# A change to a kernel

A Trainium2 kernel in raw Bass. Each change is traced through the code before it is run; then its result is given, and at the end why.

## The inputs

From the reference program:

~~~python
D_MODEL = 1024
BATCH = 1
SEQ = 256
DEPTH = 2
GRID_W = 64
CTX_LEN = 256
N_BRANCH = 3
BRANCH_W = 1024
Q_BLOCK = 128
EPS = 1e-6
ROPE_BASE = 10000.0
NEG_INF = -1e30
MLA_HEADS = 8
MLA_NOPE = 64
MLA_ROPE = 32
MLA_V = 128
MLA_Q_RANK = 384
MLA_KV_RANK = 256
DIFF_HEADS = 8
DIFF_HD = 64
DIFF_V = 2 * DIFF_HD
SWA_HEADS = 16
SWA_KV_HEADS = 4
SWA_GROUP = SWA_HEADS // SWA_KV_HEADS
SWA_HD = 64
WINDOW = 128
IN_SPLITS = (MLA_Q_RANK, MLA_KV_RANK, MLA_ROPE,
             DIFF_HEADS * 2 * DIFF_HD, DIFF_HEADS * 2 * DIFF_HD, DIFF_HEADS * DIFF_V,
             SWA_HEADS * SWA_HD, SWA_KV_HEADS * SWA_HD, SWA_KV_HEADS * SWA_HD,
             N_BRANCH * BRANCH_W, N_BRANCH * D_MODEL)
D_IN = sum(IN_SPLITS)
DEPTH_2 = 4
N_MIXERS = 3
CHUNK = 128
A_WIDTH = 2 * D_MODEL
A_GROUPS = 8
A_GROUP_DIM = A_WIDTH // A_GROUPS
HEAD_DIM = 128
B_HEADS = D_MODEL // HEAD_DIM
B_PATTERNS = ((128, 1), (512, 4), (2048, 16))
N_B_GROUPS = len(B_PATTERNS)
B_WIDTH = B_HEADS * HEAD_DIM
def setup_inputs(seed=0):
    out = dict(first_inputs(seed))
    for name, value in second_inputs(seed + 1).items():
        if name != "x":
            out[name + "_2"] = value
    return out
def setup_inputs(seed=0):
    import zlib
    import numpy as np
    out = dict(_drawn_inputs(seed))
    spreads = {}
    factors = {'b_mod': 3.304,
     'norm_g': 3.666,
     'mla_q_norm': 8.0,
     'mla_kv_norm': 8.0,
     'diff_subln': 6.383,
     'swa_sink': 8.0,
     'b_q_gain_2': 5.345,
     'b_k_gain_2': 6.35}
    for name, (base, spread) in spreads.items():
        noise = np.random.default_rng([zlib.crc32(name.encode()), seed]).standard_normal(out[name].shape)
        drawn = base * np.exp(spread * noise) if base else spread * noise
        out[name] = __import__('jax').numpy.asarray(drawn.astype(out[name].dtype))
    for name, factor in factors.items():
        out[name] = (out[name] * factor).astype(out[name].dtype)
    return out
~~~

## The kernel

This version passes the check below. Parts that the changes do not touch are left out, as marked.

~~~python
import math
from contextlib import ExitStack
import concourse.bass as bass
import numpy as np
from concourse import mybir
F32 = mybir.dt.float32
F32R = mybir.dt.float32r
ALU = mybir.AluOpType
ACT = mybir.ActivationFunctionType
AX_X = mybir.AxisListType.X
P = 128
D = 1024
KD = D // P
CTX_TILES = (0, 1)
LAT_TILES = (2, 3)
ALL_TILES = CTX_TILES + LAT_TILES
# ... lines 17 to 23 left out
OFF_SQ, OFF_SKV, OFF_Z, OFF_GM = 3744, 4768, 5280, 8352
# ... lines 25 to 32 left out
FIRST_LANDING = (7, 11, 8, 12, 5, 9, 6, 10, 0, 1, 2, 3, 4, 8, 12, 11, 0, 1, 2, 3, 4)
LAG = 3
PV_LAG = LAG + 2
PT_SLOTS = {0: 3, 1: 3, 2: 4}
NM_RING = 32
# ... lines 38 to 49 left out
    VEC[_name] = _at
    _at += _rows
# ... lines 52 to 57 stand in the diff
    def __init__(self, nc, ctx, known):
        self.nc, self.ctx, self.known = nc, ctx, known
        self.sems, self.count, self.seen = {}, {}, {}
    def sem(self, name):
        if name not in self.sems:
            self.sems[name] = self.ctx.enter_context(self.nc.semaphore(name))
        return self.sems[name]
    def up(self, name, key=None):
        self.count[name] = self.count.get(name, 0) + 1
        self.seen[name, key] = (name, self.count[name])
        return self.sem(name), 1
    def same(self, name, key, other):
        self.seen[name, key] = (other, self.count[other])
    def emptying(self, name, key, job):
        self.seen[name, key] = ("emptied", job)
    def at(self, name, key=None):
        if not self.known:
            return self.sem(name), 1
        other, value = self.known[name, key]
        if other == "emptied":
            return self.emptied(value)
        return self.sem(other), value
# ... lines 80 to 85 left out
    def filled(self, key):
        b, n = self.bank(key)
        return self.sem(f"bank{b}_filled"), n
    def emptied(self, key):
        b, n = self.bank(key)
        return self.sem(f"bank{b}_emptied"), n
    def empties(self, key):
        return self.sem(f"bank{self.bank(key)[0]}_emptied"), 1
class Unit:
    def __init__(self, kind, key, tiles, left, src, rows, col, width, **more):
        self.kind, self.key, self.tiles, self.left, self.width = kind, key, tiles, left, width
# ... lines 97 to 99 left out
        self.more = more
        self.at = []
        self.riders = []
        self.pfirst = self.plast = None
def plan():
# ... lines 105 to 107 left out
    def gemm(*args, **more):
        return place(Unit(*args, **more))
    riding = [(sums, m) for sums in (modulation_unit(*lj) for lj in SUMMED) for m in range(D // (P * KT))]
    def place(u):
        u.pfirst = len(to_split)
        for n, chunk in enumerate(u.chunks):
            u.at.append(len(chunks))
            if u.kind != "mod":
                to_split.append(len(chunks))
            chunks.append(chunk)
            if u.key in CARRIERS and n % 2:
                sums, m = riding.pop(0)
                sums.at.append(len(chunks))
                u.riders.append((n, sums, m))
                chunks.append(sums.chunks[m])
        u.plast = len(to_split) - 1
        steps.append(("gemm", u, None))
        if u.riders and u.riders[-1][2] == len(u.riders[-1][1].chunks) - 1:
            steps.append(("modulation",) + u.riders[-1][1].key[1:])
        if u.kind == "rope":
            steps.append(("rotate", u))
        return u
# ... lines 130 to 134 left out
    for l in (0, 1):
        qt = ALL_TILES if l == 0 else LAT_TILES
        w_in = ("w_in", l)
# ... lines 138 to 170 left out
            steps.append(("small",))
        gemm("z", ("z", l, 0, 0), qt, ("h", l), w_in, D, OFF_Z, 512, j=0, l=l, r=0, head=(l, 0, qt))
# ... lines 173 to 181 stand in the diff
                gemm("gm", ("gm", l, r, j), qt, ("h", l), w_in, D, OFF_GM + D * r + 512 * j, 512, j=j,
                     across=l == 0)
            if r == 2:
                steps.append(("gates", l, (0, 1) if l == 0 else (1,)))
            for j in range(2):
                if r == 2 and j == 1:
                    steps.append(("turn_acc", l, qt, 0))
                gemm("branch", ("t", l, r, j), qt, ("y", l, r), ("w_branch", l, r), D, 512 * j, 512, j=j, r=r, l=l,
                     across=l == 0)
# ... lines 191 to 225 left out
            gemm("update", ("o", l, j), qt, ("acc", l), ("w_out", l), D, 512 * j, 512, j=j, l=l, by_tile=renewing)
# ... lines 227 to 229 left out
        kind, j = i % 3, i // 3
# ... lines 231 to 313 left out
def program(nc, dram, out, known):
    ctx = ExitStack()
    with ctx:
        S = Signals(nc, ctx, known)
# ... lines 318 to 320 left out
        def place(name, shape, dt=F32, at=None):
            size = 4 * int(np.prod(shape[1:]))
            where = top[0] if at is None else at
            if at is None:
                top[0] += (size + 31) // 32 * 32
            return nc.alloc_sbuf_tensor_at(name, shape, dt, offset=where)
        X_AT = top[0]
        X = place("x", [P, 4, D])
        H_AT = top[0]
        HH = place("h_high", [P, KD, 512], F32R)
        HL = place("h_low", [P, KD, 512], F32R)
# ... lines 332 to 337 left out
        PTS_AT = top[0]
# ... lines 339 to 341 left out
        R = top[0]
        K16 = 16384
# ... lines 344 to 350 left out
        KL_X = place("k_low_by_x", [P, 8, 512], F32R, at=X_AT)
        Q_PARTS = place("q_parts", [P, 4, 4, 2, P], F32R, at=R + 4 * K16)
        KL_Q = place("k_low_by_q", [P, 16, 256], F32R, at=R)
        KL_Y = place("k_low_by_y", [P, 4, 512], F32R, at=R + 3 * K16)
        KL_ACC = place("k_low_by_acc", [P, 4, 512], F32R, at=R + 4 * K16)
        KL_K = place("k_low_by_k", [P, 4, 512], F32R, at=R + K16 + K16 // 2)
# ... lines 357 to 364 stand in the diff
        YL = place("y_low", [P, KD, 512], F32R, at=R + K16)
        MC = place("mla_c", [P, 4, QR + KVR + ROT], at=R + 3 * K16 + 20480)
        CH = place("c_high", [P, 5, 512], F32R, at=R + 3 * K16)
        CL = place("c_low", [P, 5, 512], F32R, at=R + 3 * K16 + 10240)
        XN = place("x_normed", [P, 4, D], at=R + 3 * K16)
        G = place("g", [P, 4, D], at=R + 2 * K16)
# ... lines 371 to 408 left out
        COND = place("cond", [P, KD, 2])
# ... lines 410 to 423 left out
        RL = place("row_inverse", [P, 2, 2, 16])
# ... lines 425 to 432 left out
        banks = [ctx.enter_context(nc.psum_tensor(f"bank{b}", [P, 512], F32)) for b in range(8)]
# ... lines 434 to 447 left out
        def ps(key):
            return banks[S.bank(key)[0]]
# ... lines 450 to 478 left out
        first = len(FIRST_LANDING)
# ... lines 480 to 519 left out
        def left_all(left, k):
            return (HH[:, k, :], HL[:, k, :]) if left[0] == "h" else (YH[:, k, :], YL[:, k, :])
# ... lines 522 to 528 left out
        def left_ready(left, k, t=None):
# ... lines 530 to 533 left out
            if left[0] == "h" and left[1] == 1:
                return S.at("spare_read", ("turn", "hs", (0 if t in CTX_TILES else 4) + k // 2))
            if left[0] == "h":
                return S.emptied(("turn", "h2", left[1] - 2, k // 2))
            if left[0] == "c":
# ... lines 539 to 544 stand in the diff
                return S.at("acc_split", k)
            if left[0] == "acc":
# ... lines 547 to 581 left out
        def q_scale(u):
            return {"dq": SCALE[1], "sq": SCALE[2]}.get(u.more["name"])
        def chunk_src(c):
            (src, k, kt, col, width) = chunks[c]
            w = dram[src[0]]
# ... lines 587 to 592 stand in the diff
        def _(sp):
            def rows(name, src, at, count, which):
# ... lines 595 to 622 left out
        def _(pool):
            by_key = {u.key: u for u in units}
            def load(dst, src, name):
                pool.dma_start(dst, src).then_inc(S.sem(name), 16)
# ... lines 627 to 662 left out
            def spread_keys(l):
                for b in range(2):
                    pool.wait_ge(*S.at("rope_parted", (("sk", l), b)))
                for part in (KH, KL_K):
                    for m in range(2):
                        own, other = slice(64 * m, 64 * m + 64), slice(64 - 64 * m, 128 - 64 * m)
                        pool.dma_start(part[other, 1:4:2, :],
                                       part[own, 0:4:2, :]).then_inc(S.sem(f"keys_spread{l}"), 16)
# ... lines 671 to 680 left out
            def part_queries(l, qt):
                todo = items(l, 0, qt)
                pool.wait_ge(*S.at("c_normed", (l, "q")))
                for i in range(0, len(todo), 2):
                    t, h = todo[i]
                    q = QT[0:MQ, h:h + 2, P * t:P * t + P]
                    high, low = q_pair(i)
# ... lines 688 to 690 left out
                    nc.gpsimd.tensor_copy(high, q).then_inc(*S.up("q_high", (l, i)))
                    pool.wait_ge(*S.at("q_high", (l, i)))
                    nc.gpsimd.tensor_tensor(low, q, high.bitcast(F32), ALU.subtract).then_inc(*S.up("q_parted", (l, i)))
            def sliding(l, qt):
                for t in qt:
                    for g in range(2):
                        hs = slice(8 * g, 8 * g + 8)
                        first = 8 * (2 * (t - qt[0]) + g) % NM_RING
# ... lines 699 to 701 left out
                        nc.gpsimd.tensor_tensor(ES[:, t % 2, hs], SINK[:, l, hs], NM[:, first:first + 8, 0],
                                                ALU.add).then_inc(*S.up("sink_moved", (l, t, g)))
            def load_window(l, qt):
                for t in qt:
# ... lines 706 to 711 stand in the diff
            rows("kv_norm", dram["mla_kv_norm"].rearrange("l (k p) -> (l k) p", p=P), VEC["kv_norm"], 4, 0)
            rows("subln", dram["diff_subln"], VEC["subln"], 2, 0)
# ... lines 714 to 742 left out
            for m in range(2):
                pool.wait_ge(*S.filled(("s", 0, 1, ALL_TILES[-1], DH - 1, m)))
            pool.wait_ge(S.sem("acc_saved"), 16)
            load(ACC_T[:, :, :].rearrange("p k n -> p (k n)"), acc_spill, "acc_back")
            load_window(0, ALL_TILES)
# ... lines 748 to 750 left out
                rotate(("sq", 0, j))
# ... lines 752 to 757 stand in the diff
            spread_rotated(1)
# ... lines 759 to 767 left out
                rotate(("sq", 1, j))
# ... lines 769 to 774 stand in the diff
                    load(BGROW[:, n, g, :], dram[name][0, g:g + 1, 0:ROT].to_broadcast([P, ROT]), "b_mask_landed")
            load(FNORM[:, :], dram["final_norm"].unsqueeze(0).to_broadcast([P, D]), "b_mask_landed")
            def load_spatial(j):
                load(WS[:, :, :], dram["a_w_s_2"][j].rearrange("g i j -> i g j"), "spatial_landed")
            def load_gain(j):
                load(GAIN[:, :], dram["a_v_gain_2"][j:j + 1, :].to_broadcast([P, 2048]), "gain_landed")
            pool.wait_ge(*S.filled(("turn", "acc", 1, KD - 1)))
# ... lines 782 to 795 left out
        def _(pe):
# ... lines 797 to 820 left out
            def gemm_by_tile(u):
                step = 0
                for t in u.tiles:
                    b = take("wide", (u.key, t))
                    for n, (src, k0, kt, col, width) in enumerate(u.chunks):
# ... lines 826 to 832 left out
                        for kk in range(kt):
                            k = k0 + kk
                            once(left_ready(u.left, k, t))
                            high, low = left_high_low(u.left, k, t)
# ... lines 837 to 847 left out
            def gemm_by_side(u):
                open_banks = {}
                step = 0
                for side in (CTX_TILES, LAT_TILES):
                    for n, (src, k0, kt, col, width) in enumerate(u.chunks):
# ... lines 853 to 859 left out
                        for t in side:
# ... lines 861 to 863 left out
                            for kk in range(kt):
                                k = k0 + kk
                                once(left_ready(u.left, k, t))
                                high, low = left_high_low(u.left, k, t)
# ... lines 868 to 878 left out
            def gemm(u, turned):
# ... lines 880 to 906 left out
                for n, (src, k0, kt, col, width) in enumerate(u.chunks):
# ... lines 908 to 914 left out
                    if u.more.get("tail") and n in (1, 2):
                        l, r, qt = u.more["tail"]
                        done = len(items(l, r, qt))
                        if n == 1:
                            attend(l, r, qt, done, done + LAG)
# ... lines 920 to 926 stand in the diff
                    for t in u.tiles:
                        if n == 0:
                            open_banks[t] = take(u.more.get("pool", "wide"), (u.key, t))
                        b = open_banks[t]
                        for kk in range(kt):
                            k = k0 + kk
                            once(left_ready(u.left, k, t))
# ... lines 934 to 941 stand in the diff
                                mm = pe.matmul(o, wl, high, start=False, stop=(k == u.kt - 1))
                                continue
                            wh, wl = WH[:, slot, kk, 0:width], WL[:, slot, kk, 0:width]
                            pe.matmul(o, high, wh, start=(k == 0), stop=False)
                            pe.matmul(o, high, wl, start=False, stop=False)
                            mm = pe.matmul(o, low, wh, start=False, stop=(k == u.kt - 1))
# ... lines 948 to 957 left out
            def gemm_turned(u):
# ... lines 959 to 961 left out
                for n, (src, k0, kt, col, width) in enumerate(u.chunks):
# ... lines 963 to 967 left out
                    for b in range(last + 1):
# ... lines 969 to 972 left out
                        for kk in range(kt):
# ... lines 974 to 976 left out
                            high, low = HH[:, k, a:512], HL[:, k, a:512]
# ... lines 978 to 987 left out
            def keys_and_values(u):
# ... lines 989 to 1003 left out
                for side, tiles in (("ctx", CTX_TILES), ("lat", LAT_TILES)):
                    b = take("wide", (u.key, side))
                    for t in tiles:
                        o = banks[b][:, 256 * (t % 2):256 * (t % 2) + 256]
                        for k in range(u.kt):
                            high, low = left_high_low(u.left, k, t)
# ... lines 1010 to 1036 left out
            def turn(key, parts, pool="turn", after=()):
                for event in after:
                    once(S.at(*event))
                b = take(pool, key)
                for src, col in parts:
                    p, m = src.shape
                    mm = pe.transpose(banks[b][0:m, col:col + p], src, IDENT[0:p, 0:p])
                mm.then_inc(*fills(b))
# ... lines 1045 to 1108 left out
                          [(("turn", "c", l, k), [(MC[:, t, P * k:P * k + P], P * t) for t in tiles], "turn4",
                            [("c_normed", (l, part))]) for k in C_PIECES[part]])
                if part == "kv":
                    rot = slice(QR + KVR - NOPE, QR + KVR + ROT)
                    turn_late(3, [(("turn", "rot", l), [(MC[:, t, rot], P * t) for t in tiles], "turn4",
                                   [("k_rot", l)])])
# ... lines 1115 to 1141 left out
            def attend(l, r, qt, start=FIRST, stop=None):
                todo = items(l, r, qt)
                width = VALUE[r]
                for i in range(start, stop or len(todo)):
                    if r == 0 and i % 2 == 0 and i < len(todo):
                        for n in (i, i + 1):
# ... lines 1148 to 1151 left out
                            high, low = (part[:, n % 2, :] for part in q_pair(n))
# ... lines 1153 to 1155 left out
                            pe.matmul(banks[b][:, 0:nk], high, kl, start=False, stop=True).then_inc(*fills(b))
# ... lines 1157 to 1180 left out
                    if r == 2 and i % 2 == 0 and PV_LAG < i < len(todo):
                        pair_values(l, todo, i - PV_LAG - 1)
                    if LAG <= i < len(todo) + LAG:
                        t, h = todo[i - LAG]
                        pe.wait_ge(*S.at("probs", (l, r, t, h)))
                        pr = probs_at(r, i - LAG)
# ... lines 1187 to 1194 stand in the diff
                        g, gn = h // GROUP[r], h % GROUP[r]
                        if gn == 0:
# ... lines 1197 to 1212 left out
            def pair_values(l, todo, n):
# ... lines 1214 to 1230 left out
                    for m in range(2):
                        S.same("pt_used", (l, 2, n + m), f"bank{b}_filled")
# ... lines 1233 to 1247 stand in the diff
            def turn_acc(l, qt, half):
                if l == 0:
# ... lines 1250 to 1387 left out
        def _(act):
            prepared = [0]
# ... lines 1390 to 1396 stand in the diff
                tables[0] += 1
# ... lines 1398 to 1401 left out
            def prepare(upto):
                while prepared[0] < min(upto, len(to_split)):
                    n = prepared[0]
                    c = to_split[n]
                    _, _, kt, _, width = chunks[c]
                    raw, landed = landing(c)
                    act.wait_ge(*landed)
                    act.wait_ge(*S.at("w_used", to_split[n - PART_SLOTS] if n >= PART_SLOTS else last_in_part[n]))
                    nc.scalar.activation(WH[:, n % PART_SLOTS, 0:kt, 0:width], raw[:, 0:kt, 0:width],
                                         ACT.Copy).then_inc(*S.up("w_high", c))
                    prepared[0] += 1
            def take_spare():
                n = spares[0]
                spares[0] += 1
                if n >= 2:
                    act.wait_ge(*S.nth("spare_read", n - 1))
                return spare(n)
            def gemm(u, turned):
                if turned and turns_inside(u):
                    prepare(u.plast + PART_SLOTS - 1)
                    turn_qk(turned)
                    turned = None
                if u.kind == "mod":
                    if u.key[2] == 3:
                        prepare(1)
                    take_modulation(u.key)
                    if u.key[2] == 3:
                        prepare(2)
                    return
# ... lines 1431 to 1436 stand in the diff
                for n, t in enumerate(u.tiles):
                    take_out(u, t)
                    if turned:
                        turn_piece(turned, n)
                if turned:
                    for n in range(len(u.tiles), len(turned.tiles)):
                        turn_piece(turned, n)
                if u.key in before_norm:
                    prepare(u.plast + PART_SLOTS + 1)
                if u.key[0] == "z" and u.key[2:] == (0, 0):
                    load_table(ACT.Exp)
# ... lines 1448 to 1475 left out
            def take_modulation(key):
# ... lines 1477 to 1480 left out
                nc.scalar.copy(MODROW[0:98, :], ps((key, 0))[0:98, 0:256]).then_inc(*S.empties((key, 0)))
# ... lines 1482 to 1488 left out
            def take_out(u, t):
                w = u.width
                for key in ((u.key, t),):
# ... lines 1492 to 1515 left out
                    if u.kind == "mla_c":
                        off = u.more["off"]
                        nc.scalar.copy(MC[:, t, off:off + w], src[:, 0:w]).then_inc(*S.empties(key))
                    elif u.kind == "mla_q":
                        st = stage(stage_no[key])
                        nc.scalar.copy(st[:, 0:w], src[:, 0:w]).then_inc(*S.empties(key))
                        if t in CTX_TILES:
                            S.emptying("staged", key, key)
                    elif u.kind == "mla_kv":
                        j = u.more["j"]
                        if t == "keys":
# ... lines 1527 to 1529 left out
                            last.then_inc(*S.up("turned_high", key))
                            continue
                        nc.scalar.copy(V[:, 0:2, 256 * j:256 * j + 256],
                                       src.rearrange("p (t f) -> p t f", t=2)).then_inc(*S.empties(key))
                    elif u.kind == "value":
                        j = u.more["j"]
                        nc.scalar.copy(V[:, t, 512 * j:512 * j + w], src[:, 0:w]).then_inc(*S.empties(key))
                    elif u.kind == "z" and u.key[2:] == (0, 0):
# ... lines 1538 to 1544 stand in the diff
                    elif u.kind == "a_v":
                        j = u.more["j"]
                        nc.scalar.activation(VV[:, t - 2, 512 * j:512 * j + 512], src[:, :], ACT.Identity,
                                             **x_scale(u, t)).then_inc(*S.up("a_v_out", key))
                        nc.scalar.activation(take_spare(), src[:, :], ACT.Square,
# ... lines 1550 to 1569 left out
                    elif u.kind == "b_z":
                        j = u.more["j"]
                        nc.scalar.activation(YB[:, t - 2, 512 * j:512 * j + 512], src[:, :],
                                             ACT.Sigmoid, **x_scale(u, t)).then_inc(*S.up("b_sigmoid", key))
# ... lines 1574 to 1577 left out
                    elif u.kind == "c_z":
                        j = u.more["j"]
                        nc.scalar.activation(YC[:, t - 2, 512 * j:512 * j + 512], src[:, :],
                                             ACT.Sigmoid, **x_scale(u, t)).then_inc(*S.up("c_sigmoid", key))
            def vectors():
                for n, (dst, rows) in enumerate(((VCOL, NVEC), (VCOL2, NVEC2))):
                    act.wait_ge(*S.filled(("vec", n)))
                    nc.scalar.copy(dst[:, :], ps(("vec", n))[:, 0:rows]).then_inc(*S.empties(("vec", n)))
            def condition():
# ... lines 1587 to 1589 left out
                nc.scalar.activation(SIGC[:, :, :], src, ACT.Sigmoid).then_inc(*S.empties("cond"))
# ... lines 1591 to 1691 left out
            def high(key, dst, src, scale=None):
# ... lines 1693 to 1698 left out
            def turn_h2(i, half):
                if not half:
                    prepare(by_key[last_unit[i]].pfirst + 2 + PART_SLOTS)
                for k in (4 * half, 4 * half + 2):
# ... lines 1703 to 1708 left out
                    last.then_inc(*S.up("turned_high", key))
                if half:
                    prepare(by_key[first_unit[i]].pfirst + 2 + PART_SLOTS)
            def mla_norm(l, part, tiles):
# ... lines 1713 to 1720 left out
                act.wait_ge(*S.at("c_variance", (l, part)))
                nc.scalar.activation(STAT[:, 1, at + tiles[0]:at + 4], STAT[:, 1, at + tiles[0]:at + 4],
                                     ACT.Sqrt).then_inc(*S.up("c_deviation", (l, part)))
# ... lines 1724 to 1731 left out
                    high(("turn", "rot", l), KH[NOPE:MQ, 0, :], ps(("turn", "rot", l))[NOPE:MQ, :])
# ... lines 1733 to 1751 left out
            def attend(l, r, qt, start=FIRST, stop=None):
# ... lines 1753 to 1756 left out
                for i in range(start, stop or len(todo) + (LAG if r < 2 else PV_LAG + 1)):
# ... lines 1758 to 1781 left out
                    if r == 2 and i % 8 == 2 and i > 8:
                        tt, hh = todo[i - LAG]
                        hs = slice(hh - 7, hh + 1)
                        act.wait_ge(*S.at("sink_moved", (l, tt, hh // 8)))
                        nc.scalar.activation(ES[:, tt % 2, hs], ES[:, tt % 2, hs],
                                             ACT.Exp).then_inc(*S.up("sink_exp", (l, tt, hh // 8)))
                    if r < 2 and LAG <= i < len(todo) + LAG and (r == 1 or (i - LAG) % 2):
                        turned(l, r, todo, i - LAG)
            def turned(l, r, todo, n):
# ... lines 1791 to 1795 left out
                act.wait_ge(*S.filled(key))
# ... lines 1797 to 1808 stand in the diff
                for t in tiles:
# ... lines 1810 to 1820 left out
            def turn_y(l, r, qt):
                a = P * qt[0]
                for k in range(KD):
                    if k == 4:
# ... lines 1825 to 1830 stand in the diff
                    prepare(by_key[("t", l, 2, 1)].pfirst + 1 + PART_SLOTS)
                a = P * qt[0]
                for k in range(4 * half, 4 * half + 4):
                    key = ("turn", "acc", l, k)
                    if l == 0:
                        act.wait_ge(*S.at("acc_summed", (0, 2, k % 4, half)))
                        nc.scalar.activation(AH_G[:, k, :], ACC_T[:, k, :],
                                             ACT.Copy).then_inc(*S.up("turned_high", key))
# ... lines 1839 to 1850 left out
            def gates(l, kinds):
                for s in kinds:
                    for j in range(2):
                        key = ("gate", l, s, j)
                        act.wait_ge(*S.filled(key))
                        nc.scalar.copy(gate(l, s, j), halves(ps(key)[:, :])).then_inc(*S.empties(key))
# ... lines 1857 to 1868 left out
            def a_split(i, t):
                act.wait_ge(*S.at("a_v_normed", (i, t)))
                nc.scalar.activation(VVH[:, t - 2, :], VV[:, t - 2, :], ACT.Copy).then_inc(*S.up("a_v_high", (i, t)))
            def a_mix(i, j):
                pass
            def turn_wide(i, q):
                for h in range(2):
                    k = 4 * q + 2 * h
                    key = ("turn", "wide", i, k // 2)
                    if i == 2:
# ... lines 1879 to 1883 left out
                        last.then_inc(*S.up("turned_high", key))
# ... lines 1885 to 1940 left out
        def _(dve):
# ... lines 1942 to 1950 left out
            def prepare(upto):
                while prepared[0] < min(upto, len(to_split)):
                    c = to_split[prepared[0]]
                    _, _, kt, _, width = chunks[c]
                    dve.wait_ge(*S.at("w_high", c))
                    s = prepared[0] % PART_SLOTS
                    raw, _ = landing(c)
                    if prepared[0] < PART_SLOTS:
                        dve.wait_ge(*S.at("w_used", last_in_part[PART_SLOTS + prepared[0]]))
                    v.tensor_tensor(WL[:, s, 0:kt, 0:width], raw[:, 0:kt, 0:width],
                                    WH[:, s, 0:kt, 0:width].bitcast(F32), ALU.subtract).then_inc(*S.up("w_low", c))
                    prepared[0] += 1
                    if c in carried:
                        add_modulation(*carried[c])
            def add_modulation(c, sums, m):
# ... lines 1966 to 1977 left out
                for kk in range(KT):
                    k = KT * m + kk
                    for s in sides:
                        part, scale = mod_sums(l, j)[:, s, :], COND[:, k, s:s + 1]
# ... lines 1982 to 1991 left out
            def low(key, dst, src, hi, scale=None):
                dve.wait_ge(*S.at("turned_high", key))
# ... lines 1994 to 1999 left out
            def gemm(u, turned):
                if turned and turns_inside(u):
                    prepare(u.plast + PART_SLOTS - 1)
                    turn_qk(turned)
                    turned = None
                if u.kind == "mod":
                    return
                if u.key == ("o", 0, 1):
                    renew(u)
                    return
                prepare(u.plast + (1 if u.key[0] == "sv" else PART_SLOTS))
                if u.kind == "rope":
                    return
                for n, t in enumerate(u.tiles):
                    take_out(u, t)
                    if turned:
                        turn_piece(turned, n)
                if turned:
                    for n in range(len(u.tiles), len(turned.tiles)):
                        turn_piece(turned, n)
                if u.key in before_norm:
                    prepare(u.plast + PART_SLOTS + 1)
# ... lines 2022 to 2043 left out
            def take_out(u, t):
                for key in ((u.key, t),):
# ... lines 2046 to 2049 left out
                    if kind == "mla_kv":
                        if t == "keys":
                            l = u.more["l"]
                            dve.wait_ge(*S.at("turned_high", key))
# ... lines 2054 to 2074 left out
                    elif kind in ("z", "a_z"):
                        sg = spare(spares[0])
# ... lines 2077 to 2089 stand in the diff
                            y = U[:, t - 2, cols]
                            name, k2 = "wide_gated", (u.more["i"], t, j)
                        if kind == "z" and u.more["r"] == 1:
# ... lines 2093 to 2331 left out
            def split_h(which):
# ... lines 2333 to 2346 left out
                for k in which:
# ... lines 2348 to 2352 left out
                    dve.wait_ge(*S.at("turned_high", key))
                    v.tensor_tensor(HL[:, k, :], spare(spares[0] + k - which[0]), HH[:, k, :].bitcast(F32),
                                    ALU.subtract).then_inc(*S.up("spare_read", key))
# ... lines 2356 to 2358 left out
            def turn_h2(i, half):
                if not half:
                    prepare(by_key[last_unit[i]].pfirst + 2 + PART_SLOTS)
                for k in (4 * half, 4 * half + 2):
                    key = ("turn", "h2", i, k // 2)
                    dve.wait_ge(*S.at("turned_high", key))
# ... lines 2365 to 2372 left out
            def mla_norm(l, part, tiles):
                _, cols, at = C_PART[part]
                a, b = at + tiles[0], at + 4
                dve.wait_ge(*S.at("c_squares", (l, part)))
                v.tensor_scalar(STAT[:, 1, a:b], STAT[:, 0, a:b], 1.0 / (cols.stop - cols.start), EPS, ALU.mult,
                                ALU.add).then_inc(*S.up("c_variance", (l, part)))
                dve.wait_ge(*S.at("c_deviation", (l, part)))
# ... lines 2380 to 2382 left out
                ins.then_inc(*S.up("c_normed", (l, part)))
# ... lines 2384 to 2426 left out
                attend(l, r, qt, 0, FIRST)
# ... lines 2428 to 2434 stand in the diff
                        t, h = todo[i]
# ... lines 2436 to 2452 left out
                    if r != 1 and LAG <= i < len(todo) + LAG and (i - LAG) % 2 == 0:
# ... lines 2454 to 2456 left out
                        nk = P * len(key_tiles(t))
                        if n >= PT_SLOTS[r]:
# ... lines 2459 to 2465 stand in the diff
                    combine(l, stop - 1, *todo[stop - 1])
# ... lines 2467 to 2475 left out
            def outputs(l, r, t, g):
                n = GROUP[r]
# ... lines 2478 to 2494 stand in the diff
                        f = slice(w * h, w * h + w)
                        ins = v.scalar_tensor_tensor(out=Y[:, t, f], in0=src[:, h, :], scalar=RL[:, t % 2, 0, h:h + 1],
                                                     in1=ACC[:, t, f], op0=ALU.mult, op1=ALU.mult)
                    ins.then_inc(*S.empties(key))
                    S.emptying("y_gated", (l, 0, t, 0), key)
# ... lines 2500 to 2511 left out
            def head_norm(l, qt):
                a = 8 * qt[0]
                v.tensor_scalar(STAT[:, 1, a:32], STAT[:, 0, a:32], 1.0 / P, EPS, ALU.mult,
                                ALU.add).then_inc(*S.up("head_variance", l))
# ... lines 2516 to 2527 stand in the diff
            def turn_acc(l, qt, half):
# ... lines 2529 to 2531 left out
                for k in range(4 * half, 4 * half + 4):
                    key = ("turn", "acc", l, k)
                    if l == 0:
                        dve.wait_ge(*S.at("turned_high", key))
                        v.tensor_tensor(AL[:, k, :], ACC_T[:, k, :], AH_G[:, k, :].bitcast(F32),
                                        ALU.subtract).then_inc(*S.up("acc_split", k))
# ... lines 2538 to 2573 left out
            def a_split(i, t):
                dve.wait_ge(*S.at("a_v_high", (i, t)))
                v.tensor_tensor(VVL[:, t - 2, :], VV[:, t - 2, :], VVH[:, t - 2, :].bitcast(F32),
                                ALU.subtract).then_inc(*S.up("a_v_split", (i, t)))
# ... lines 2578 to 2588 left out
            def turn_wide(i, q):
                for h in range(2):
                    k = 4 * q + 2 * h
                    key = ("turn", "wide", i, k // 2)
                    if i == 2:
                        dve.wait_ge(*S.at("turned_high", key))
# ... lines 2595 to 2624 left out
            def b_attend():
                todo = [(t, h) for t in LAT_TILES for h in range(BH)]
                for i in range(FIRST, len(todo) + B_LAG + 3):
                    if i == 8:
                        prepare(by_key[("x2", 1, 0)].pfirst + PART_SLOTS)
                    if i < len(todo):
                        t, h = todo[i]
                        if i >= 4:
                            tt, hh = todo[i - 4]
                            dve.wait_ge(*S.filled(("bpt", tt, hh, 1 if tt == 3 else 0)))
                        b_maximum(i, t, h)
                    if i >= B_LAG + 3 and todo[i - B_LAG - 3][1] % 4 == 3:
                        t, g = todo[i - B_LAG - 3][0], todo[i - B_LAG - 3][1] // 4
                        hs = slice(4 * g, 4 * g + 4)
# ... lines 2639 to 2730 left out
~~~

## The check

Each version is built for the chip and then run in the instruction-level simulator with its race detector on. The run must end, and the outputs must be finite and agree with the reference within bounds. A version can fail by a data race, a semaphore race, a deadlock, NaN or inf, wrong values, a read of memory that it has not written, or a refusal by the build. The simulator fills memory that was never written with NaN and refuses most reads of bytes that still belong to an earlier tile. The race detector takes semaphore waits and drains, with what follows from them, as order. Queue order serves between TensorE's matmuls and transposes, except in the row-tile case below; on another engine it does not order a compute instruction's write after an earlier compute instruction's read, whatever the distance. It also counts as data races, when nothing orders them, two engines on one PSUM bank and 32-partition quadrant, reads included; two matmuls from different row tiles of one tiling mode into one bank and quadrant; and two Pool instructions in which different Q7 cores both read or both write the same 16 partitions, the cores being counted from each operand's start partition. A wait on an engine's compute instruction covers its earlier compute instructions. Most reads of SBUF or PSUM bytes last written under another tensor's name are refused, padding included.

## Change 1, to the kernel above

~~~diff
--- before.py
+++ after.py
@@ -52,6 +52,8 @@
 NVEC = _at
 VEC2 = {"b_s": 0, "c_scale": 16, "b_q": 32, "b_k": 35}
 NVEC2 = 38
+def z_blocks(l, r, qt):
+    return range(4) if r == 2 else qt
 def summed_sides(l, j):
     return (1,) if l and j > 3 else (0, 1)
 class Signals:
@@ -173,9 +175,10 @@
         with_turn(pend.pop(0))
         def finish(r):
             if r:
-                gemm("z", ("z", l, r, 0), qt, ("h", l), w_in, D, OFF_Z + D * r, 512, j=0, l=l, r=r, tail=(l, r, qt))
-            gemm("z", ("z", l, r, 1), qt, ("h", l), w_in, D, OFF_Z + D * r + 512, 512, j=1, l=l, r=r,
-                 tail=None if r else (l, r, qt))
+                gemm("z", ("z", l, r, 0), z_blocks(l, r, qt), ("h", l), w_in, D, OFF_Z + D * r, 512, j=0, l=l, r=r,
+                     tail=(l, r, qt), across=r == 2, first=P * qt[0])
+            gemm("z", ("z", l, r, 1), z_blocks(l, r, qt), ("h", l), w_in, D, OFF_Z + D * r + 512, 512, j=1, l=l, r=r,
+                 tail=None if r else (l, r, qt), across=r == 2, first=P * qt[0])
             for j in range(2):
                 if j == 1:
                     steps.append(("turn_y", l, r, qt))
@@ -357,8 +360,11 @@
         V = place("v", [P, 4, D], at=R + 2 * K16)
         WINDOW = V[:, 0:2, 256:768]
         PTS_V = V[:, 2, 256:768]
-        OUT_V = V[:, 3, 256:768]
+        RECIP = place("row_inverses", [P, 2, 8, 4], at=R + 2 * K16 + 4 * (3 * D + 256))
+        RECIP_T = place("row_inverses_turned", [64, P], at=R + 2 * K16 + 4 * (3 * D + 320))
         Y = place("y", [P, 4, D], at=R + 3 * K16)
+        YT = place("y_turned", [P, KD, 512], at=R + 3 * K16)
+        RB = {0: place("row_inverses_by_x", [P, KD, 512], at=X_AT), 1: place("row_inverses_lat", [P, KD, 256], at=X_AT)}
         ACC = place("acc", [P, 4, D], at=R + 4 * K16)
         ACC_T = place("acc_turned", [P, KD, 512], at=R + 4 * K16)
         YH = place("y_high", [P, KD, 512], F32R, at=R)
@@ -539,6 +545,8 @@
                 return S.emptied(("turn", "c", left[1], k))
             if left[0] == "ckv":
                 return S.emptied(("turn", "c", left[1], 3 + k))
+            if left[0] == "y" and left[2] == 2:
+                return S.at("y_parted", (left[1], k))
             if left[0] == "y":
                 return S.emptied(("turn", "y", left[1], left[2], k))
             if left[0] == "acc" and left[1] == 0:
@@ -587,6 +595,7 @@
             for i in src[1:]:
                 w = w[i]
             return w[P * k:P * (k + kt), col:col + width].rearrange("(k p) n -> p k n", p=P)
+        inverses = nc.dram_tensor("row_inverses_kept", [2, 64 * P], F32, kind="Internal").ap()
         acc_spill = nc.dram_tensor("acc_spill", [P, 4 * D], F32, kind="Internal").ap()
         block = ctx.enter_context(nc.Block())
         @block.sync
@@ -706,6 +715,15 @@
                     for j in range(2):
                         pool.wait_ge(*S.emptied((("t", l, 1, j), t)))
                 load(WINDOW, dram["k_swa_mask"].rearrange("t p f -> p t f"), "window_landed")
+            def spread_inverses(l, qt):
+                pool.wait_ge(*S.emptied(("inverses", l)))
+                load(inverses[l].rearrange("(n q) -> n q", q=P), RECIP_T[:, :], f"inverses_kept{l}")
+                pool.wait_ge(S.sem(f"inverses_kept{l}"), 16)
+                kept = inverses[l].rearrange("(m k t q) -> m k t q", m=2, k=KD, t=4)
+                for m in range(2):
+                    load(RB[l][64 * m:64 * m + 64, :, :].rearrange("p k (t q) -> p k t q", q=P),
+                         kept[m:m + 1, :, qt[0]:4, :].to_broadcast([64, KD, len(qt), P]), f"inverses_landed{l}")
+                pool.wait_ge(*S.at("y_scaled", (l, KD - 1)))
             rows("b_mod", dram["b_mod"].rearrange("l (k p) -> (l k) p", p=P), VEC["b_mod"], 48, 0)
             rows("norm_g", dram["norm_g"].rearrange("l (k p) -> (l k) p", p=P), VEC["norm_g"], 16, 0)
             rows("q_norm", dram["mla_q_norm"].rearrange("l (k p) -> (l k) p", p=P), VEC["q_norm"], 6, 0)
@@ -752,6 +770,7 @@
             sliding(0, ALL_TILES)
             for h in (SH - 2, SH - 1):
                 pool.wait_ge(*S.filled(("s", 0, 2, ALL_TILES[-1], h, 0)))
+            spread_inverses(0, ALL_TILES)
             for t in ALL_TILES:
                 x = dram["ctx"] if t in CTX_TILES else dram["x"]
                 load(X[:, t, :], x[0, P * (t % 2):P * (t % 2) + P, :], f"x{t}_back")
@@ -769,6 +788,7 @@
             sliding(1, LAT_TILES)
             for h in (SH - 2, SH - 1):
                 pool.wait_ge(*S.filled(("s", 1, 2, LAT_TILES[-1], h, 0)))
+            spread_inverses(1, LAT_TILES)
             load(BMASK[:, :, :], dram["k_b_mask"].rearrange("g p f -> p g f"), "b_mask_landed")
             for n, name in enumerate(("b_q_gain_2", "b_k_gain_2")):
                 for g in range(NBG):
@@ -920,7 +940,7 @@
                         else:
                             attend(l, r, qt, done + LAG, done + PV_LAG)
                     if u.more.get("tail") and n == 3 and u.more["r"] == 2:
-                        turn_out(u.more["l"], u.more["tail"][2][-1], 1)
+                        turn_inverses(u.more["l"])
                     c = u.at[n]
                     pe.wait_ge(*S.at("w_low", c))
                     slot = part_of[c] % PART_SLOTS
@@ -934,8 +954,10 @@
                             high, low = left_high_low(u.left, k, t)
                             o = banks[b][:, 0:width]
                             if u.more.get("across"):
-                                high, low = left_all(u.left, k)
+                                a = u.more.get("first", 0)
+                                high, low = (part[:, a:512] for part in left_all(u.left, k))
                                 block = slice(P * t, P * t + P)
+                                o = banks[b][:, a:512]
                                 wh, wl = WH[:, slot, kk, block], WL[:, slot, kk, block]
                                 pe.matmul(o, wh, high, start=(k == 0), stop=False)
                                 pe.matmul(o, wh, low, start=False, stop=False)
@@ -1187,8 +1209,6 @@
                         turn(("pt", l, r, t, h), [(pr[:, P * n:P * n + P], P * n) for n in range(len(key_tiles(t)))])
                     if r == 2 and i % 2 == 0 and i >= len(todo):
                         pair_values(l, todo, i - PV_LAG - 1)
-                    if r == 2 and i % 8 == 7 and i > 8:
-                        turn_out(l, todo[i - PV_LAG - 3][0], todo[i - PV_LAG - 3][1] // 8)
                     if r < 2 and i >= PV_LAG:
                         n_item = i - PV_LAG
                         t, h = todo[n_item]
@@ -1233,15 +1253,15 @@
                 else:
                     mm.then_inc(*S.up("pt_used", (l, 2, n)))
                     S.same("pt_used", (l, 2, n + 1), "pt_used")
-            def turn_out(l, t, g):
-                pe.wait_ge(*S.at("out_saved", (l, t, g)))
-                turn(("o", l, 2, t, g), [(OUT_V[:, P * q:P * q + P], P * q) for q in range(4)], "back")
+            def turn_inverses(l):
+                turn(("inverses", l), [(RECIP[:, :, :, :].rearrange("p m k t -> p (m k t)"), 0)], "back",
+                     [("inverted", (l, LAT_TILES[-1], 1))])
             def head_squares(l, tiles):
                 pass
             def head_norm(l, qt):
                 pass
             def turn_y(l, r, qt):
-                for half in range(2):
+                for half in range(2) if r < 2 else ():
                     turn_late(1 + half, [(("turn", "y", l, r, k), [(Y[:, t, P * k:P * k + P], P * t) for t in qt],
                                           "turn4", [("y_gated", (l, r, t, half)) for t in qt])
                                          for k in range(4 * half, 4 * half + 4)])
@@ -1390,7 +1410,6 @@
             spares = [0]
             known_rstd = set()
             mods = []
-            outs = []
             tables = [0]
             def load_table(func):
                 n = tables[0]
@@ -1431,6 +1450,11 @@
                 if u.key == ("o", 0, 1):
                     renew(u)
                     return
+                if u.key[0] == "z" and u.key[2:] == (2, 0):
+                    prepare(u.plast + 2)
+                    key = ("inverses", u.key[1])
+                    act.wait_ge(*S.filled(key))
+                    nc.scalar.copy(RECIP_T[:, :], ps(key)[0:64, 0:P]).then_inc(*S.empties(key))
                 prepare(u.plast + (1 if u.key[0] == "sv" else PART_SLOTS))
                 if u.kind == "rope":
                     return
@@ -1538,7 +1562,8 @@
                         nc.scalar.activation(ACC[:, t, 0:512], src[:, :],
                                              ACT.Sigmoid).then_inc(*S.up("z_sigmoid", key))
                     elif u.kind in ("z", "a_z"):
-                        nc.scalar.activation(take_spare(), src[:, :], ACT.Sigmoid,
+                        a = u.more.get("first", 0) if u.more.get("across") else 0
+                        nc.scalar.activation(take_spare()[:, a:512], src[:, a:512], ACT.Sigmoid,
                                              **x_scale(u, t)).then_inc(*S.up("spare_written", key))
                     elif u.kind == "gm":
                         nc.scalar.activation(gated_sum(u, t)[1], src[:, :], ACT.Sigmoid).then_inc(*S.empties(key))
@@ -1797,12 +1822,10 @@
                 nc.scalar.copy(turned_at(r, n)[:, 0:nk], ps(key)[:, 0:nk]).then_inc(*S.empties(key))
             def save_out(l, t, h):
                 key = ("ot", l, t, h // 8)
-                if outs:
-                    act.wait_ge(*S.filled(("o",) + outs[-1]))
-                outs.append((l, 2, t, h // 8))
+                k = 4 * (h // 8)
                 act.wait_ge(*S.filled(key))
-                nc.scalar.copy(OUT_V, ps(key)[:, :]).then_inc(*S.empties(key))
-                S.emptying("out_saved", (l, t, h // 8), key)
+                nc.scalar.copy(YT[:, k:k + 4, P * t:P * t + P],
+                               ps(key)[:, :].rearrange("p (k q) -> p k q", k=4)).then_inc(*S.empties(key))
             def head_squares(l, tiles):
                 if tiles == LAT_TILES[-1:]:
                     prepare(by_key[("z", l, 1, 0)].pfirst + 1 + PART_SLOTS)
@@ -1825,6 +1848,11 @@
                         prepare(by_key[("gm", l, r, 1)].pfirst + 1 + PART_SLOTS)
                     key = ("turn", "y", l, r, k)
                     col = VEC["subln"] + l
+                    if r == 2:
+                        act.wait_ge(*S.at("y_scaled", (l, k)))
+                        nc.scalar.activation(YH[:, k, a:512], YT[:, k, a:512],
+                                             ACT.Copy).then_inc(*S.up("turned_high", key))
+                        continue
                     high(key, YH[:, k, a:512], ps(key)[:, a:512], scale=VCOL[:, col:col + 1] if r == 1 else None)
             def turn_acc(l, qt, half):
                 if half == 0:
@@ -2077,13 +2105,21 @@
                         spares[0] += 1
                         dve.wait_ge(*S.at("spare_written", key))
                         if kind == "z":
-                            ins = v.tensor_tensor(sg, sg, src[:, :], ALU.mult)
+                            a = u.more["first"] if u.more.get("across") else 0
+                            sg = sg[:, a:512]
+                            ins = v.tensor_tensor(sg, sg, src[:, a:512], ALU.mult)
                         else:
                             ins = v.scalar_tensor_tensor(out=sg, in0=src[:, :], scalar=RSTD[:, t - 2:t - 1], in1=sg,
                                                          op0=ALU.mult, op1=ALU.mult)
                         ins.then_inc(*S.empties(key))
                         dve.wait_ge(*S.emptied(key))
-                        if kind == "z":
+                        if kind == "z" and u.more["r"] == 2:
+                            l = u.more["l"]
+                            for tt in ALL_TILES if l == 0 else LAT_TILES:
+                                dve.wait_ge(*S.emptied(("ot", l, tt, j)))
+                            y = YT[:, 4 * j + t, a:512]
+                            name, k2 = "y_gated", (l, 2, t, j)
+                        elif kind == "z":
                             y = Y[:, t, cols]
                             name, k2 = "y_gated", (u.more["l"], u.more["r"], t, j)
                         else:
@@ -2428,7 +2464,7 @@
             def attend(l, r, qt, start=FIRST, stop=None):
                 todo = items(l, r, qt)
                 last_in_group = lambda n: todo[n][1] % GROUP[r] == GROUP[r] - 1
-                for i in range(start, stop or len(todo) + PV_LAG + (2 if r < 2 else 5)):
+                for i in range(start, stop or len(todo) + PV_LAG + (2 if r < 2 else 0)):
                     if i == (len(todo) // 2 + 2 if l and r < 2 else len(todo)):
                         prepare(by_key[("z", l, r, 0 if r else 1)].pfirst + PART_SLOTS)
                     if i < len(todo):
@@ -2459,7 +2495,7 @@
                             dve.wait_ge(*S.at("pt_used", (l, r, n - PT_SLOTS[r])))
                         dve.wait_ge(*S.filled(key))
                         v.tensor_copy(turned_at(r, n)[:, 0:nk], ps(key)[:, 0:nk]).then_inc(*S.empties(key))
-                    n = i - PV_LAG - (2 if r < 2 else 5)
+                    n = i - PV_LAG - (2 if r < 2 else 0)
                     if n >= 0 and last_in_group(n):
                         outputs(l, r, todo[n][0], todo[n][1] // GROUP[r])
                 if r == 1 and stop == len(todo):
@@ -2478,17 +2514,17 @@
                 hs = slice(n * g, n * g + n)
                 key = ("o", l, r, t, g)
                 w = VALUE[r]
-                if r != 2:
-                    dve.wait_ge(*S.filled(key))
                 sums = LS[:, t % 2, 0, hs]
                 if r == 2:
                     dve.wait_ge(*S.at("sink_exp", (l, t, g)))
                     link(v.tensor_tensor(RL[:, t % 2, 1, hs], sums, ES[:, t % 2, hs], ALU.add))
                     S.same("sink_added", (l, t, g), "vector_step")
-                    sums = RL[:, t % 2, 1, hs]
+                    v.reciprocal(RECIP[:, :, 4 * g:4 * g + 4, t].rearrange("p m k -> p k m"),
+                                 RL[:, t % 2, 1, hs].rearrange("p (k m) -> p k m", m=2)
+                                 ).then_inc(*S.up("inverted", (l, t, g)))
+                    return
+                dve.wait_ge(*S.filled(key))
                 link(v.reciprocal(RL[:, t % 2, 0, hs], sums))
-                if r == 2:
-                    dve.wait_ge(*S.filled(key))
                 src = ps(key)[:, :].rearrange("p (h f) -> p h f", h=n)
                 if (r, g) == (0, 0):
                     for h in range(n):
@@ -2516,12 +2552,26 @@
                 dve.wait_ge(*S.at("head_deviation", l))
                 link(v.reciprocal(STAT[:, 2, a:32], STAT[:, 1, a:32]))
                 prepare(by_key[("z", l, 1, 0)].pfirst + 2 + PART_SLOTS)
+            def scale_y(l, k, a):
+                dve.wait_ge(*S.at("y_gated", (l, 2, k % 4, k // 4)))
+                v.tensor_tensor(YT[:, k, a:512], YT[:, k, a:512], RB[l][:, k, :],
+                                ALU.mult).then_inc(*S.up("y_scaled", (l, k)))
             def turn_y(l, r, qt):
                 a = P * qt[0]
+                if r == 2:
+                    dve.wait_ge(S.sem(f"inverses_landed{l}"), 32)
+                    scale_y(l, 0, a)
                 for k in range(KD):
                     if k == 4:
                         prepare(by_key[("gm", l, r, 1)].pfirst + 1 + PART_SLOTS)
                     key = ("turn", "y", l, r, k)
+                    if r == 2:
+                        if k + 1 < KD:
+                            scale_y(l, k + 1, a)
+                        dve.wait_ge(*S.at("turned_high", key))
+                        v.tensor_tensor(YL[:, k, a:512], YT[:, k, a:512], YH[:, k, a:512].bitcast(F32),
+                                        ALU.subtract).then_inc(*S.up("y_parted", (l, k)))
+                        continue
                     col = VEC["subln"] + l
                     low(key, YL[:, k, a:512], ps(key)[:, a:512], YH[:, k, a:512],
                         scale=VCOL[:, col:col + 1] if r == 1 else None)
~~~

### Trace

1. The hunks in order.
- `z_blocks`: r == 2 gives range(4), otherwise qt.
- Plan: the z units of r = 2 become `across`, with `first=P*qt[0]`.
- Placement: `OUT_V` goes. `RECIP` [P,2,8,4] and `RECIP_T` [64,P] lie in V's bytes, `YT` in Y's, `RB` at X_AT.
- `left_ready` for y with r = 2 becomes `y_parted`.
- DRAM `inverses` [2, 8192] is added.
- Pool: `spread_inverses`, called once per layer.
- PE: `turn_inverses` at n == 3 replaces `turn_out`; the across matmul is cut to a:512; turn_y issues nothing for r = 2.
- ACT: copies the turned inverses, takes a sigmoid on a:512, `save_out` writes YT, turn_y makes YH.
- DVE: gating into YT, attend without its 5-step tail, `RECIP` written in `outputs`, `scale_y` and YL.

2. Layout of YT. `save_out` stores `ps(key)` as k,q into `YT[:, k:k+4, P*t:P*t+P]`, with k = 0 or 4. A bank holds 4 blocks of 128 tokens, with a head pair on the partitions. Feature 128k+64m+d has head 2k+m. The z block t of unit j is `wh[block]` with start column 512j+128t, so it is feature block 4j+t, and it goes to `YT[:, 4*j + t, a:512]`. The indices agree. For l = 1, a = 256, and o is `banks[b][:, 256:512]` against high cut to 256:512; both are 256 wide. The gm and branch units have no `first`, so a = 0 for them, and their o of 512 columns is the old width.

3. Is YT written while Y is still read? The turns of ("y", l, 1, k) are read by PE. ACT's turn_y for r = 1 waits for each of those banks to be filled before attention r = 2 reaches its save_out, in step order, so PE's reads are complete. `Y[:, t, cols]` of r = 1 was written by DVE, and PE waited on `y_gated` for it. That closes the printed side.

4. Inverse values. `outputs` for r = 2 waits for `sink_exp`, and `link` carries the sum. The old code put a reciprocal on the same `sums` behind the same link, so the read-after-write is ordered if link waits; its body is left out. `RECIP[:, :, 4g:4g+4, t]` as p k m takes RL's 8 heads as (k m): head 2k+m lands at m,k. For g = 1, k is 4..7. Shapes are [P,4,2] on both sides.

5. Does the shorter attend loop still cover all groups? Its end is len+PV_LAG, and n = i-PV_LAG reaches len-1. For l = 0 there are 64 items, so n = 7, 15, ..., 63 give 8 groups. For l = 1 there are 32 items and 4 groups, with t = 2, 3 and g = 0, 1. `("inverted", (l, 3, 1))` is the last one in both layers, and DVE completion of it covers the earlier ones. The wait suffices.

6. Can the turn deadlock? PE issues it at n == 3 of ("z", l, 2, 0), before `w_low` of chunk 3. ACT first prepares up to plast+2, so chunk 3 is already split by ACT. That preparation needs only slots freed by earlier chunks. It then waits for the filled inverses. DVE's reciprocals come in attend, before its z step. No cycle shows. The four wide banks per unit for l = 1 equal the count used for l = 0.

7. Pool DMA chain. It waits for the ACT copy, stores 64 rows of 128, waits for 16, then makes two loads into RB on one semaphore, and DVE waits for 32, the total. `kept[m:m+1, :, qt[0]:4, :]` has row n = 32m+4k+t, which is RECIP's flattened order. RB covers X's bytes. KL_X readers on PE precede the inverses' turn, whose completion ACT awaited. X is reloaded after `y_scaled` 7. For l = 1, RB takes 8 KiB, which is X tiles 0 and 1 only, leaving the latent tiles alone. Closed on the printed lines.

8. DVE and ACT at turn_y. `scale_y` waits for `y_gated` of (k%4, k//4), ACT waits for `y_scaled`, DVE waits for `turned_high`, and `y_parted` releases PE. The one-ahead scale_y(k+1) touches another k. These close.

9. Who writes every byte that `turn_inverses` reads? It transposes `RECIP[:, :, :, :]`, 64 columns with t = 0..3 for each m,k. The only writer is the reciprocal in `outputs`, at column t. For l = 0, t runs 0..3 and all 64 columns are written after V's values. For l = 1, `items` runs over LAT_TILES, so only t = 2, 3 are written: offsets 2,3,6,7,... of the 64. Offsets 0,1,4,5,... are not.

10. Do layer 0's values still stand there under the name RECIP? RECIP starts at R+2*K16+4*(3*1024+256), which is `V[:, 3, 256]`, and it ends at column 320. In layer 1, V is refilled: `V[:, t, 512*j:512*j + w]` for the diff values, 8 heads of 128 = 1024 columns, and latent tile 3 is a key tile. With j = 0 that covers columns 0:512 of tile 3 and thus all of RECIP's bytes, under the name "v". The sliding values later touch only 256 columns. The unit's tile list is left out, but layer 1 cannot attend to tile 3 without those values.

11. Could a new line clear them? RECIP is a new name, so every use stands in the diff: the placement, the reciprocal, the transpose. No memset is among them. Hence the layer-1 transpose reads 32 of its 64 columns per partition from bytes last written under another tensor's name. The rows of RECIP_T for t = 0, 1 are never loaded in layer 1 (`qt[0]:4`), so the numbers would be harmless, but the check refuses most reads of another tensor's bytes.

12. RECIP_T at column 320 of tile 3 is written whole, [64,P], before its store, so it has no such gap. `take_spare()[:, a:512]` is written and read over the same columns.

13. Weighing: the orders traced hold as far as printed. The layer-1 read of RECIP's context columns occurs on every schedule, and nothing found earlier fails. The forecast is a refused read of another tensor's bytes at `turn_inverses(1)`.

Verdict before the run: it reads memory that it has not written, or goes out of bounds (chance of passing: 10 in 100).

### Result

The version failed with a data race.

~~~text
RaceCondition: Single-core race (core 0)
WRITE(g_86) without proper synchronization with prior op READ(row_inverses_turned_73) that updates inverses_kept1 to 16, but this WRITE only waited on inverses_kept1 >= 0. The prior op is SDMA packets on SWDGE queue 0 (qPoolDynamic) engines 0,1,2,3,4,5,6,7,8,9,10,11,12,13,14,15 (#54 on engine 0).
Prior Instruction I-2152 :  PL DMACopy wait:S[bank7_emptied]>=52 out=[dt.float32@row_inverses_kept_set+8192:[[128, 64], [1, 128]]] in=[dt.float32@row_inverses_turned_73_set:[[128, 64], [1, 128]]] queue=qPoolDynamic mode=Copy oob_is_err=True cce_op=AluOpType.bypass single_packet=False ant_dge_precooked=False  update:S[inverses_kept1]+=16
Current Instruction I-19535 : ACT Activation wait:S[bank2_filled]>=107 out=[dt.float32@g_86_set+3072:[[4096, 128], [1, 512]]] in=[dt.float32@bank2_set:[[512, 128], [1, 512]], 0, 1, 0] func=ActivationFunctionType.Sigmoid  update:S[bank2_emptied]++1
~~~

## Trying a fix

The prior operation is Pool's store of `RECIP_T` for layer 1, which adds 16 to `inverses_kept1`. The current one is ACT's Sigmoid into `G` from element 3072, 512 columns: likely tile 3 of ("gm", 1, 2, 0).
`RECIP_T` spans columns 3072+320 to 3072+448 from the same base, inside that write. `finish` puts gm j = 0 before `turn_y`; only there does ACT wait for `y_scaled`, which follows Pool's wait for 16. The change's placement set this off; step 7 missed it.
The bytes must survive until `turn_y`. Columns 512 to 640 of tile 3 lay in `OUT_V` and, in layer 1, meet `G` only at j = 1, so the placement suffices without a new wait.
The read of steps 9 to 11 is unreported; layer 1 also fills those columns.

~~~diff
--- before.py
+++ after.py
@@ -362,5 +362,5 @@
         PTS_V = V[:, 2, 256:768]
         RECIP = place("row_inverses", [P, 2, 8, 4], at=R + 2 * K16 + 4 * (3 * D + 256))
-        RECIP_T = place("row_inverses_turned", [64, P], at=R + 2 * K16 + 4 * (3 * D + 320))
+        RECIP_T = place("row_inverses_turned", [64, P], at=R + 2 * K16 + 4 * (3 * D + 512))
         Y = place("y", [P, 4, D], at=R + 3 * K16)
         YT = place("y_turned", [P, KD, 512], at=R + 3 * K16)
@@ -2520,4 +2520,7 @@
                     link(v.tensor_tensor(RL[:, t % 2, 1, hs], sums, ES[:, t % 2, hs], ALU.add))
                     S.same("sink_added", (l, t, g), "vector_step")
+                    if l:
+                        v.reciprocal(RECIP[:, :, 4 * g:4 * g + 4, t - 2].rearrange("p m k -> p k m"),
+                                     RL[:, t % 2, 1, hs].rearrange("p (k m) -> p k m", m=2))
                     v.reciprocal(RECIP[:, :, 4 * g:4 * g + 4, t].rearrange("p m k -> p k m"),
                                  RL[:, t % 2, 1, hs].rearrange("p (k m) -> p k m", m=2)
~~~

Before ACT reaches gm j = 1, its wait for `y_scaled` follows DVE's wait for the loads and thus Pool's wait for the store. The new range ends at column 640, inside the old `OUT_V`. The added reciprocals fill columns 0 and 1 in layer 1 with finite values that no load uses, and the event `inverted` covers them. The left-out layout of layer 0's gates and of the spares is the remaining risk, and a hidden later fault another. Chance of passing: 77 in 100.

The patched version passed the check.

The run confirms that the placement ends the reported race by giving the bytes a next writer whose waits follow the store; the patch was not run on a chip. The patch cures the fault without a new wait and gives up no part of the change. "The bytes must survive until `turn_y`" is too long: they must survive until the store has read them. The added reciprocals were not run alone and are not proven to be needed.

## Why change 1 failed

The rule comes from the message and from the page "DMA: Bandwidth & Descriptors" of the Trainium skill: only the full completion count shows that a DMA is done, so a compute engine that writes over its source must have waits or drains from which that DMA's completion follows. ACT's bank wait does not lead there, since nothing printed makes the gm matmuls of j = 0 wait for the store. Before the change `OUT_V` lay over these columns, but its reader was PE, whose own later bank-filled signal covered the read.

A chip is exposed too: a late store would send sigmoid values as row inverses (not run). The rest of the z work of r = 2 stands between ACT's copy and that write, but it is no order between the store and the write.

The trace in hindsight. Step 7 went wrong: it ends "Closed on the printed lines", having followed the DMA chain without asking who overwrites its source next. Step 12 is right that `RECIP_T` is written whole before its store, but it checked only who writes the bytes first. Step 13 repeats the error of step 7 when it says that nothing found earlier fails. Both stopped short of the printed `G = place("g", [P, 4, D], at=R + 2 * K16)`.

Steps 9 to 11 and the verdict forecast a refused read of RECIP's columns for t = 0, 1 in layer 1. The failing run reported no such refusal, although the store in its message comes after ACT's copy of that transpose; neither message nor printed code says why. The patched version fills those columns, so its pass does not test the forecast. Step 11's remark that rows for t = 0, 1 are not loaded in layer 1 is right.

To carry over. When a DMA reads a scratch buffer, as here where it takes TensorE's place, list every tensor placed over its bytes and check that the waits of the next compute engine to write there lead back to that DMA's full completion count. A later bank-filled wait covers TensorE's own reads, and a DMA's read only if TensorE's waits lead back to that DMA.
